# A change to a kernel

A Trainium2 kernel in raw Bass. Each change is traced through the code before it is run; then its result is given, and at the end why.

## The inputs

From the reference program:

~~~python
D_MODEL = 2048
BATCH = 1
SEQ = 256
DEPTH = 2
DEC_BATCH = 8
DEC_SEQ = 1
PAST_LEN = 2048
PAGE_SIZE = 128
RET_HEADS = 8
RET_HEAD_DIM = 128
RET_WIDTH = RET_HEADS * RET_HEAD_DIM
CONV_CH = D_MODEL - RET_WIDTH
MIX_WIDTH = RET_WIDTH + CONV_CH
CONV_K = 31
P_DIM = 256
RET_CHUNK = 128
ROPE_BASE = 10000.0
EPS = 1e-6
IN_COLS = 4 * RET_WIDTH + 3 * CONV_CH
SPLITS = (RET_WIDTH, 2 * RET_WIDTH, 3 * RET_WIDTH, 4 * RET_WIDTH,
          4 * RET_WIDTH + CONV_CH, 4 * RET_WIDTH + 2 * CONV_CH)
kernel_name = "hymba_retention_conformer_step"
_drawn_inputs = setup_inputs
def setup_inputs(seed: int = 0) -> dict:
    key = jax.random.key(seed)
    ks = jax.random.split(key, 24)
    f32 = jnp.float32
    nrm = lambda k, shape, s: jax.random.normal(k, shape, f32) * s
    gain = lambda k, shape: 1.0 + 0.02 * jax.random.normal(k, shape, f32)
    return {
        "x_prompt": nrm(ks[0], (BATCH, SEQ, D_MODEL), 1.0),
        "x_sample": nrm(ks[1], (DEC_BATCH, DEC_SEQ, D_MODEL), 1.0),
        "state_ret": nrm(ks[2], (DEPTH, DEC_BATCH, RET_HEADS, RET_HEAD_DIM, RET_HEAD_DIM), 0.05),
        "state_conv": nrm(ks[3], (DEPTH, DEC_BATCH, CONV_K - 1, CONV_CH), 0.5),
        "p_prompt": nrm(ks[4], (DEPTH, BATCH, SEQ, P_DIM), 1.0),
        "p_sample": nrm(ks[5], (DEPTH, DEC_BATCH, DEC_SEQ, P_DIM), 1.0),
        "w_in": nrm(ks[6], (DEPTH, D_MODEL, IN_COLS), D_MODEL ** -0.5),
        "w_out": nrm(ks[7], (DEPTH, MIX_WIDTH, D_MODEL), MIX_WIDTH ** -0.5),
        "g_ret": gain(ks[8], (DEPTH, RET_WIDTH)),
        "w_dw": nrm(ks[9], (DEPTH, CONV_K, CONV_CH), CONV_K ** -0.5),
        "b_dw": nrm(ks[10], (DEPTH, CONV_CH), 0.01),
        "g_cn": gain(ks[11], (DEPTH, CONV_CH)),
        "b_cn": nrm(ks[12], (DEPTH, CONV_CH), 0.01),
        "w_pw2": nrm(ks[13], (DEPTH, CONV_CH, CONV_CH), CONV_CH ** -0.5),
        "b_pw2": nrm(ks[14], (DEPTH, CONV_CH), 0.01),
        "g_pre": gain(ks[15], (DEPTH, D_MODEL)),
        "g_post": gain(ks[16], (DEPTH, D_MODEL)),
        "w_ple": nrm(ks[17], (DEPTH, P_DIM, D_MODEL), P_DIM ** -0.5),
        "g_ple": gain(ks[18], (DEPTH, D_MODEL)),
        "w_ple_gate": nrm(ks[19], (DEPTH, D_MODEL, D_MODEL), D_MODEL ** -0.5),
    }
def setup_inputs(seed=0):
    import zlib
    import numpy as np
    out = dict(_drawn_inputs(seed))
    spreads = {}
    factors = {'g_ret': 52.244,
     'b_dw': 4.937,
     'g_cn': 75.985,
     'b_cn': 151.718,
     'b_pw2': 103.993,
     'g_post': 8.339,
     'g_ple': 13.16}
    for name, (base, spread) in spreads.items():
        noise = np.random.default_rng([zlib.crc32(name.encode()), seed]).standard_normal(out[name].shape)
        drawn = base * np.exp(spread * noise) if base else spread * noise
        out[name] = __import__('jax').numpy.asarray(drawn.astype(out[name].dtype))
    for name, factor in factors.items():
        out[name] = (out[name] * factor).astype(out[name].dtype)
    return out
~~~

## The kernel

This version passes the check below. Parts that the changes do not touch are left out, as marked.

~~~python
import numpy as np
import concourse.bass as bass
from concourse import mybir
from contextlib import ExitStack
import itertools
F32 = mybir.dt.float32
F32R = mybir.dt.float32r
ACT = mybir.ActivationFunctionType
ALU = mybir.AluOpType
AX = mybir.AxisListType
P = 128
DEPTH, D_MODEL, SEQ, DEC, PAST = 2, 2048, 256, 8, 2048
HEADS, CONV, TAPS, P_DIM = 8, 1024, 31, 256
EPS = 1e-6
R = SEQ + DEC
KT = D_MODEL // P
CT = CONV // P
PT = P_DIM // P
PAD = TAPS - 1
# ... lines 20 to 27 stand in the diff
K_KDEC = K_SIN + R
K_GE = K_KDEC + 2 * HEADS
K_GAM = K_GE + 3 * HEADS
# ... lines 31 to 37 stand in the diff
    c[:, K_ID:K_ID + P] = np.eye(P)
    c[:, K_TRI:K_TRI + P] = np.triu(np.ones((P, P)))
    half = P // 2
    inv = (10000.0 ** -(np.arange(half) / half)).astype(np.float32)
# ... lines 42 to 48 left out
    for h in range(HEADS):
        for chunk in range(2):
            c[:, K_KDEC + 2 * h + chunk] = np.exp(-log_g[h] * (row + P * chunk)) * P ** -0.5
            c[:, K_GE + 3 * h + chunk] = EPS * np.exp(-2 * log_g[h] * (row + P * chunk))
        c[:, K_GE + 3 * h + 2] = EPS
        c[:, K_GAM + h] = np.exp(log_g[h])
# ... lines 55 to 61 stand in the diff
BANKS = 4
def bank_free_at(l, quad):
    return quad + (TILES // BANKS * l + 1)
def read_out_at(l, quad):
    return quad + (TILES // BANKS * l + 2)
class Signals:
    def __init__(self, nc):
# ... lines 69 to 76 left out
        self.scp_out = nc.alloc_semaphore("scp_out")
# ... lines 78 to 98 left out
        self.esq_used = nc.alloc_semaphore("esq_used")
# ... lines 100 to 113 left out
        self.tanh_ready = nc.alloc_semaphore("tanh_ready")
        self.u_ready = nc.alloc_semaphore("u_ready")
        self.ust_ready = nc.alloc_semaphore("ust_ready")
# ... lines 117 to 122 stand in the diff
        self.ln_squared = nc.alloc_semaphore("ln_squared")
        self.ln_scaled = nc.alloc_semaphore("ln_scaled")
        self.silu_ready = nc.alloc_semaphore("silu_ready")
# ... lines 126 to 152 left out
def build(nc, ctx, x_t, p_t, s_ret, s_conv, vecs_d, consts_d, w_in, w_pw, w_out, w_ple, w_gate,
          y_t, sp_out, scp_out, ss_out, scs_out):
    sb_at = {}
    cursor = [(nc.sbuf_base + 31) // 32 * 32]
    def sb(name, shape, dt=F32, at=None):
        size = int(np.prod(shape[1:])) * 4
        where = cursor[0] if at is None else at
        if at is None:
            cursor[0] = (cursor[0] + size + 31) // 32 * 32
        assert where + size <= nc.sbuf_usable_end, (name, where, size)
        sb_at[name] = (where, where + size)
        return nc.alloc_sbuf_tensor_at(name, shape, dt, offset=where)
# ... lines 165 to 167 left out
    a_hi = sb("a_hi", [P, KT, R], F32R)
    a_lo = sb("a_lo", [P, KT, R], F32R)
    b_hi = sb("b_hi", [P, KT, R], F32R)
    b_lo = sb("b_lo", [P, KT, R], F32R)
    c_buf = sb("c_buf", [P, CT, R], at=sb_at["b_hi"][0] + CT * R * 4)
    gc_buf = sb("gc_buf", [P, CT, R], at=sb_at["b_lo"][0] + CT * R * 4)
    c_lo = sb("c_lo", [P, CT, R], F32R, at=sb_at["c_buf"][0])
# ... lines 175 to 182 stand in the diff
    cst = sb("cst", [P, KW])
    ones = sb("ones", [P, P])
    ones_mean = sb("ones_mean", [P, P])
    r_x = sb("r_x", [P, R])
    r_t = sb("r_t", [P, R])
    acc = [sb(f"acc{i}", [P, R]) for i in range(2)]
# ... lines 189 to 193 left out
    m_buf = sb("m_buf", [P, KT, R], at=work)
    e_buf = sb("e_buf", [P, KT, R], at=sb_at["m_buf"][1])
    u_buf = sb("u_buf", [P, CT, UW], at=work)
    ln_sq = sb("ln_sq", [P, CT, R], at=work)
    c_hi = sb("c_hi", [P, CT, R], F32R, at=work)
    ust = sb("ust", [P, CT, TAPS, DEC], at=sb_at["u_buf"][1])
    s_new = sb("s_new", [P, DEC * P], at=sb_at["u_buf"][1])
    heads_at = sb_at["ust"][1]
    sprod = sb("sprod", [P, CT // 2, DEC, TAPS], at=heads_at)
# ... lines 203 to 221 left out
    cursor[0] = max(heads_end, sb_at["e_buf"][1])
    p_in = sb("p_in", [P, PT, R])
    assert sb_at["sprod"][1] <= sb_at["vbd"][1]
    def sm(name, at, n):
        return small[:, at:at + n]
# ... lines 227 to 236 left out
    accum_all = nc.alloc_psum_tensor("accum_all", [P, BANKS, 512], F32)
    ps = [nc.alloc_psum_tensor(f"ps{i}", [P, 512], F32) for i in range(BANKS, 8)]
    accum = [accum_all[:, b, :] for b in range(BANKS)]
# ... lines 240 to 244 left out
    acc_free = [nc.alloc_semaphore(f"acc_{b}_free") for b in range(BANKS)]
    ST_X, ST_LN, ST_M, ST_E = range(4)
    def stat_at(l, k):
        return 4 * l + k + 1
    def stat_bank(k):
# ... lines 250 to 255 stand in the diff
        return vecs[:, l, bass.ds(at, n)]
    def wide(ap, shape):
        return ap.unsqueeze(1).to_broadcast(shape)
# ... lines 259 to 262 left out
    def _(sp):
        def load(l, slab, j, src, first_row, first=False):
            if not first:
                sp.wait_ge(s.lo_ready, slab + (SLABS * l - 1))
            side = (SLABS * l + j) % RAW
            sp.dma_start(raw[:, side, :], src[bass.ds(first_row, P), :]).then_inc(raw_in[side], 16)
        def load_x(g):
            sp.dma_start(x[:, 4 * g:4 * g + 4, :], x_t[:, 4 * g:4 * g + 4, :]).then_inc(s.x_in[g], 16)
        for l in range(DEPTH):
            in_row = 56 * l
            for j in range(4):
                for g in {(0, 0): (0,), (0, 1): (1, 2, 3)}.get((l, j), ()):
                    load_x(g)
                load(l, S_C + j, j, w_in, P * (in_row + (40, 32)[j % 2] + j // 2), first=l == 0 and j < RAW)
            with sp.Fori(1, 4) as i:
                for j in range(4):
                    load(l, 4 * i + (S_C + j), j, w_in, P * (2 * i + (in_row + (40, 32)[j % 2] + j // 2)))
            with sp.Fori(0, HEADS) as h:
                for j in range(4):
                    load(l, 4 * h + (S_H + j), j, w_in, P * (h + (in_row + HEADS * j)))
            with sp.Fori(0, 2) as i:
                for j in range(4):
                    load(l, 4 * i + (S_G + j), j, w_in, P * (4 * i + (in_row + 48 + j)))
            for j in range(4):
                load(l, S_W + j, j, w_pw, P * (4 * l + j))
# ... lines 288 to 298 stand in the diff
        for i in range(4):
            sp.wait_ge(s.xnew, KT * (DEPTH - 1) + 4 * i + 4)
            sp.dma_start(y_t[:, 4 * i:4 * i + 4, :], x[:, 4 * i:4 * i + 4, :]).then_inc(s.y_out, 16)
        sp.wait_ge(s.state_out, 16 * HEADS * DEPTH)
        sp.wait_ge(s.sprompt_out, 16 * HEADS * DEPTH + 1)
        sp.wait_ge(s.scp_out, 16 * DEPTH)
# ... lines 305 to 307 left out
    def _(pe):
        def gemm(l, quad, bank, slab, j, at, k_tiles, operands, k_wait=None, among={}, fresh=True, weights=None):
            slot = (SLABS * l + j) % RING
            w_hi, w_lo = weights or (whi[:, slot, :], wlo[:, slot, :])
            pe.wait_ge(acc_free[bank], bank_free_at(l, quad))
            if fresh:
                pe.wait_ge(s.lo_ready, slab + (SLABS * l + 1))
            for k in range(k_tiles):
                if k_wait:
                    k_wait(k)
                if k in among:
                    among[k]()
                w = at + P * k
                hi, lo = operands(k)
                pe.matmul(accum[bank][:, 0:R], w_hi[:, w:w + P], hi, start=k == 0, stop=False)
                pe.matmul(accum[bank][:, 0:R], w_hi[:, w:w + P], lo, start=False, stop=False)
                mm = pe.matmul(accum[bank][:, 0:R], w_lo[:, w:w + P], hi, start=False, stop=k == k_tiles - 1)
            mm.then_inc(s.tile_done, 1)
        in_a = lambda k: (a_hi[:, k, :], a_lo[:, k, :])
        in_b = lambda k: (b_hi[:, k, :], b_lo[:, k, :])
        in_c = lambda k: (c_hi[:, k, :], c_lo[:, k, :])
        mixed = lambda k: in_b(k) if k < HEADS else in_a(k - HEADS)
        in_p = lambda k: in_a(CT + k)
        def stat_sum(l, k, *bufs):
            bank = stat_bank(k)
            for c, r in enumerate((0, P, R - P)):
                for n, buf in enumerate(bufs):
                    mm = pe.matmul(bank[:, c:c + 1], buf[:, r:r + P], ones[:, 0:1], start=n == 0,
                                   stop=n == len(bufs) - 1)
            mm.then_inc(s.sum_done, 1)
        def stat_bcast(l, k):
            pe.wait_ge(s.stat_rs, stat_at(l, k))
            bank = stat_bank(k)
            column = lambda c: rs[:, c:c + 1].to_broadcast([P, P])
            pe.matmul(bank[:, 0:P], column(0), ident, start=True, stop=True)
            pe.matmul(bank[:, P:2 * P], column(1), ident, start=True, stop=True)
            pe.matmul(bank[:, 2 * P:R], column(2), cst[:, K_ID + P - DEC:K_ID + P], start=True,
                      stop=True).then_inc(s.bcast_done, 1)
# ... lines 346 to 384 left out
        def three_tiles(l, tile, slab, operands, k_wait, behind):
            step = KT // H_GROUPS
            for g, t in itertools.product(range(H_GROUPS), range(3)):
                slot = (SLABS * l + slab + t) % RING
                if g == 0:
                    pe.wait_ge(acc_free[t], bank_free_at(l, tile // BANKS))
                    pe.wait_ge(s.lo_ready, slab + (SLABS * l + t + 1))
                if t == 0:
                    k_wait(g)
                for k in range(step * g, step * g + step):
                    w, out = slice(P * k, P * k + P), accum[t][:, 0:R]
                    hi, lo = operands(k)
                    pe.matmul(out, whi[:, slot, w], hi, start=k == 0, stop=False)
                    pe.matmul(out, whi[:, slot, w], lo, start=False, stop=False)
# ... lines 399 to 403 left out
        def head(l, h, prev, turn):
            for j in range(4):
                gemm(l, h + T_H // BANKS, j, 4 * h + (S_H + j), j, 0, KT, in_a)
# ... lines 407 to 410 left out
        def sum_x():
            if l:
                pe.wait_ge(s.xsq_used, KT * l)
                stat_sum(l, ST_X, acc[3 * l % 2])
# ... lines 415 to 417 left out
        for l in range(DEPTH):
            if l == 0:
                pe.wait_ge(s.consts_set, 1)
            for j in range(4):
                gemm(l, 0, j, S_C + j, j, 0, KT, in_a,
                     k_wait=(lambda k: pe.wait_ge(s.xin_ready, KT * l + k + 1)) if j == 0 else None,
                     among={1: {4 if l else 13: sum_x}, 2: {2 if l else 8: lambda: stat_bcast(l, ST_X)}}.get(j, {}))
            with pe.Fori(1, 4) as i:
                for j in range(4):
                    gemm(l, i, j, 4 * i + (S_C + j), j, 0, KT, in_a)
# ... lines 428 to 430 left out
            with pe.Fori(2, HEADS) as h:
                head(l, h, True, True)
            def mean_over_channels():
                pe.wait_ge(s.ln_summed, 2 * l + 1)
                pe.wait_ge(s.p_ready, HEADS * (l + 1))
                pe.matmul(ps_po[:, 0:R], ones_mean[:, :], acc[(3 * l + 1) % 2][:, :], start=True,
                          stop=True).then_inc(s.mean_done, 1)
            def variance_sum():
                pe.wait_ge(s.sprompt_ready, HEADS * (l + 1))
                pe.wait_ge(s.ln_summed, 2 * l + 2)
                stat_sum(l, ST_LN, acc[3 * l % 2])
# ... lines 442 to 448 stand in the diff
                gemm(l, (T_G + t) // BANKS, t % BANKS, S_G + t, t % 4, 0, KT, in_a, among=among.get(t, {}))
                if t == 0:
                    ret_turn(l, 6)
                    ret_scores(l, 7)
            for j in range(4):
                for e in range(2):
                    gemm(l, (T_W + 2 * j) // BANKS, (2 * j + e) % BANKS, S_W + j, j, e * CT * P, CT, in_c, fresh=e == 0,
# ... lines 456 to 459 left out
            for j in range(4):
                gemm(l, T_O // BANKS, j, S_O + j, j, 0, KT, mixed,
                     k_wait=(lambda k: pe.wait_ge(s.ret_ready, HEADS * l + k + 2) if k < HEADS
                             else pe.wait_ge(s.cout_ready, CT * l + k - HEADS + 1)) if j == 0 else None)
            with pe.Fori(1, 3) as i:
# ... lines 465 to 479 stand in the diff
                     weights=(pb_hi, pb_lo))
                if e == 0:
                    pe.wait_ge(s.msq_used, out_squares_used(l, KT - 1))
                    pe.wait_ge(s.msq_ready, KT * (l + 1))
                    stat_sum(l, ST_M, acc[(3 * l + 1) % 2], sq[:, (KT - 1) % 2, :])
                if e == 2:
                    stat_bcast(l, ST_M)
            def sum_e():
                pe.wait_ge(s.esq_used, PLE_HALF * (l + 1))
# ... lines 489 to 497 stand in the diff
    @block.scalar
    def _(act):
        def next_hi(l, body, j, tile):
            slot, side = (SLABS * l + j) % RING, (SLABS * l + j) % RAW
            act.wait_ge(raw_in[side], body * 32 + 16 * ((SLABS * l + j + 4) // RAW + 1))
            act.wait_ge(s.tile_done, tile_done_at(l, tile))
            nc.scalar.activation(whi[:, slot, :], raw[:, side, :], ACT.Copy).then_inc(s.hi_ready, 1)
        def conv_in(l, i):
            for j in range(4):
                ct = 2 * i + j // 2
                if j % 2 == 0:
                    next_hi(l, i, j, 4 * i + j)
                    act.wait_ge(acc_free[j], read_out_at(l, i))
                    nc.scalar.activation(tmp[2][:, :], tmp[0][:, :], ACT.Tanh, scale=0.5).then_inc(s.tanh_ready, 1)
                else:
                    next_hi(l, i, j, 4 * i + j)
# ... lines 514 to 537 left out
        def gate_silu(l, h):
            n = h + HEADS * l
            act.wait_ge(acc_free[3], read_out_at(l, h + (T_H // BANKS - 1)))
            act.wait_ge(s.rt_ready, n)
            nc.scalar.activation(sg[:, :], gz[:, :], ACT.Silu).then_inc(s.sg_ready, 1)
        def head(l, h, prev, turn):
# ... lines 544 to 546 left out
            act.wait_ge(s.tile_done, tile_done_at(l, 4 * h + T_H))
# ... lines 548 to 551 left out
            nc.scalar.activation(zw[64:P, 0, :], accum[0][0:64, 0:R], ACT.Copy).then_inc(acc_free[0], 1)
            if prev:
                ret_rows(l, h)
            next_hi(l, 4 + h, 0, 4 * h + T_H)
            act.wait_ge(s.tile_done, tile_done_at(l, 4 * h + (T_H + 1)))
            nc.scalar.activation(zs[:, 1, :], accum[1][:, 0:R], ACT.Copy)
            nc.scalar.activation(zw[0:64, 1, :], accum[1][64:P, 0:R], ACT.Copy)
            nc.scalar.activation(zw[64:P, 1, :], accum[1][0:64, 0:R], ACT.Copy).then_inc(acc_free[1], 1)
# ... lines 560 to 565 left out
            next_hi(l, 4 + h, 1, 4 * h + (T_H + 1))
            act.wait_ge(s.tile_done, tile_done_at(l, 4 * h + (T_H + 2)))
            nc.scalar.activation(vt[:, :], accum[2][:, 0:R], ACT.Copy).then_inc(acc_free[2], 1)
# ... lines 569 to 574 left out
            next_hi(l, 4 + h, 2, 4 * h + (T_H + 2))
            next_hi(l, 4 + h, 3, 4 * h + (T_H + 3))
# ... lines 577 to 597 left out
        def channel_silu(l, c):
            act.wait_ge(s.ln_scaled, 2 * l + 1 + c // 4)
            nc.scalar.activation(c_buf[:, c, :], c_buf[:, c, :], ACT.Silu, bias=vec(l, V_BCN + c),
# ... lines 601 to 608 left out
        for g in range(4):
            act.wait_ge(s.x_in[g], 16)
            for k in range(4 * g, 4 * g + 4):
                nc.scalar.activation(a_hi[:, k, :], x[:, k, :], ACT.Copy,
# ... lines 613 to 616 left out
        for g in range(4):
            nc.scalar.activation(e_buf[:, 4 * g:4 * g + 4, :], x[:, 4 * g:4 * g + 4, :],
                                 ACT.Square).then_inc(s.sq0_ready, 1)
        first_hi(2)
        first_hi(3)
        for l in range(DEPTH):
# ... lines 623 to 629 left out
            with act.Fori(0, 4) as i:
# ... lines 631 to 633 left out
            act.dma_start(scp_out[l, :, :, :], u_buf[:, :, SEQ:SEQ + PAD]).then_inc(s.scp_out, 16)
# ... lines 635 to 645 left out
            with act.Fori(2, HEADS) as h:
                head(l, h, True, True)
            for t in range(CT):
# ... lines 649 to 656 left out
                if t == 1:
                    act.wait_ge(s.ln_centered, l + 1)
                    act.wait_ge(s.scp_out, 16 * (l + 1))
                    nc.scalar.activation(ln_sq[:, :, :], c_buf[:, :, :], ACT.Square).then_inc(s.ln_squared, 1)
                act.wait_ge(acc_free[t % BANKS], read_out_at(l, (T_G + t) // BANKS))
# ... lines 662 to 669 left out
                next_hi(l, 12 + t // 4, t % 4, T_G + t)
                for part, c0, c1 in {4: ((0, 0, 2), (1, 2, 4)), 5: ((2, 4, 8),)}.get(t, ()):
# ... lines 672 to 674 left out
                    nc.scalar.activation(c_hi[:, c0:c1, :], c_buf[:, c0:c1, :], ACT.Copy).then_inc(s.chi_ready, 1)
            act.wait_ge(s.tile_done, tile_done_at(l, T_W - 1))
            act.wait_ge(s.p_in, 16 * (l + 1))
            nc.scalar.activation(a_hi[:, CT:CT + PT, :], p_in[:, :, :], ACT.Copy).then_inc(s.phi_ready, 1)
            for j in range(4):
                for e in range(2):
                    act.wait_ge(acc_free[(2 * j + e) % BANKS], read_out_at(l, (T_W + 2 * j) // BANKS))
                    nc.scalar.activation(a_hi[:, 2 * j + e, :], gc_buf[:, 2 * j + e, :],
                                         ACT.Copy).then_inc(s.cohi_ready, 1)
                next_hi(l, 14, j, T_W + 2 * j + 1)
# ... lines 685 to 688 left out
            def m_out(n, tile, bank):
                act.wait_ge(s.tile_done, tile_done_at(l, tile))
                act.wait_ge(s.msq_used, out_squares_used(l, n - 1))
                nc.scalar.activation(sq[:, bank % 2, :], accum[bank][:, 0:R], ACT.Square).then_inc(s.msq_ready, 1)
                nc.scalar.activation(rows(m_buf, n), accum[bank][:, 0:R], ACT.Copy,
                                     scale=vec(l, n + V_POST)).then_inc(acc_free[bank], 1)
            def e_out(pair):
# ... lines 696 to 705 stand in the diff
                if g == H_GROUPS // 2:
# ... lines 707 to 728 stand in the diff
            e_out(6)
            h_hi(1)
# ... lines 731 to 737 stand in the diff
                t = 4 * i + j
                act.wait_ge(s.tile_done, tile_done_at(l, t + T_T))
                if not isinstance(i, int) or t >= 2:
                    act.wait_ge(s.xnew, t + (KT * l - 1))
                nc.scalar.activation(tmp[j % 2][:, :], accum[j][:, 0:R], ACT.Tanh, scale=0.5).then_inc(acc_free[j], 1)
            def next_x(t, side):
                act.wait_ge(s.xnew, t + (KT * l + 1))
                if not isinstance(t, int) or t >= 2:
                    act.wait_ge(s.xsq_used, t + (KT * l - 1))
                nc.scalar.activation(rows(a_hi, t), rows(x, t), ACT.Copy,
                                     scale=vec(l + 1, t + V_PRE)).then_inc(s.xhi_ready, 1)
                nc.scalar.activation(sq[:, side, :], rows(x, t), ACT.Square).then_inc(s.xsq_ready, 1)
            def gate_hi(i, j):
                next_hi(l, i + (19 + (j + 1) // 4), (j + 1) % 4, 4 * i + (j + T_T))
# ... lines 752 to 756 left out
            with act.Fori(1, 3) as i:
# ... lines 758 to 774 left out
    def _(dve):
        v = nc.vector
        dw = lambda l, at: vecs[:, l, bass.ds(at + V_DW, 1)]
        def lo(l, body, j):
            slot, side = (SLABS * l + j) % RING, (SLABS * l + j) % RAW
            dve.wait_ge(s.hi_ready, body * 4 + (SLABS * l + j + 1))
            v.tensor_tensor(wlo[:, slot, :], raw[:, side, :], whi[:, slot, :].bitcast(F32),
                            ALU.subtract).then_inc(s.lo_ready, 1)
        def x_lo(l, t):
            dve.wait_ge(s.xhi_ready, t + (KT * l + 1))
            v.scalar_tensor_tensor(rows(a_lo, t), rows(x, t), vec(l, t + V_PRE), rows(a_hi, t).bitcast(F32),
                                   ALU.mult, ALU.subtract).then_inc(s.xin_ready, 1)
        def stat_scale(l, k, width):
            dve.wait_ge(s.sum_done, stat_at(l, k))
            v.tensor_scalar(st, stat_bank(k)[:, 0:3], 1.0 / width, EPS, ALU.mult, ALU.add).then_inc(s.stat_scaled, 1)
        def stat_read(l, k, dst, by=1.0):
            dve.wait_ge(s.bcast_done, stat_at(l, k))
            bank = stat_bank(k)
            v.tensor_scalar(dst[:, :], bank[:, 0:R], by, None, ALU.mult).then_inc(s.bcast_read, 1)
        def factors(l):
            at = 5 * l
# ... lines 796 to 800 left out
            dve.wait_ge(s.rfac_step, at + 4)
# ... lines 802 to 805 left out
        def conv_b(l, i, j):
            dve.wait_ge(s.tile_done, tile_done_at(l, 4 * i + j))
            v.tensor_tensor(tmp[0][:, :], accum[j][:, 0:R], r_x[:, :], ALU.mult).then_inc(acc_free[j], 1)
        def conv_a(l, i, j):
            dve.wait_ge(s.tile_done, tile_done_at(l, 4 * i + j))
            if l or not isinstance(i, int) or j > 1:
                dve.wait_ge(s.u_ready, 2 * i + j // 2 + CT * l)
            v.scalar_tensor_tensor(tmp[1][:, :], accum[j][:, 0:R], 0.5, r_x[:, :], ALU.mult,
                                   ALU.mult).then_inc(acc_free[j], 1)
        def conv_u(l, i, j):
            ct = 2 * i + j // 2
            dve.wait_ge(s.tanh_ready, ct + (CT * l + 1))
            dve.wait_ge(acc_free[j], read_out_at(l, i))
            v.scalar_tensor_tensor(u_flat[:, bass.ds(ct * UW + PAD, R)], tmp[2][:, :], 1.0, tmp[1][:, :], ALU.add,
                                   ALU.mult).then_inc(s.u_ready, 1)
        def taps(l, done, ct, k0, k1, first, last):
# ... lines 822 to 824 left out
            for m in range(first, last):
                src = u_flat[:, bass.ds(ct * UW + (k0 + m), SEQ)]
                w = dw(l, ct * TAPS + (k0 + m))
                if m == 0 and k0 == 0:
                    dve.wait_ge(s.u_ready, ct + (CT * l + 1))
                    v.tensor_scalar(even, src, w, vec(l, ct + V_BDW), ALU.mult, ALU.add).then_inc(s.tap_done, 1)
                elif m == 0:
                    dve.wait_ge(s.tap_done, done)
                    v.scalar_tensor_tensor(even, src, w, even, ALU.mult, ALU.add).then_inc(s.tap_done, 1)
                elif m == 1:
                    dve.wait_ge(s.tap_done, done + 1)
                    v.tensor_scalar(odd, src, w, None, ALU.mult).then_inc(s.tap_done, 1)
                else:
                    out = odd if m % 2 else even
                    dve.wait_ge(s.tap_done, done + (m - 1))
                    v.scalar_tensor_tensor(out, src, w, out, ALU.mult, ALU.add).then_inc(s.tap_done, 1)
            if last == k1 - k0:
                dve.wait_ge(s.tap_done, done + (k1 - k0))
                v.tensor_tensor(even, even, odd, ALU.add).then_inc(s.tap_done, 1)
        def sample_products(l, half):
            if half == 0:
# ... lines 846 to 849 left out
            c0, n = half * CT // 2, CT // 2
# ... lines 851 to 854 left out
        def sample_sums(l, half):
            dve.wait_ge(s.sconv_step, 5 * l + 2 * half + 1)
            n = CT // 2 * DEC
            v.tensor_reduce(r_t[:, half * n:half * n + n], sprod[:, :, :, :].rearrange("p c b k -> p (c b) k"), AX.X,
                            ALU.add).then_inc(s.sconv_step, 1)
            if half:
                dve.wait_ge(s.sconv_step, 5 * l + 4)
                bias = vecs[:, l, V_BDW:V_BDW + CT].unsqueeze(2).to_broadcast([P, CT, DEC])
                v.tensor_tensor(c_buf[:, :, SEQ:R], r_t[:, 0:CT * DEC].rearrange("p (c b) -> p c b", c=CT), bias,
                                ALU.add).then_inc(s.sconv_step, 1)
# ... lines 865 to 871 left out
        def ret_state(l, h):
# ... lines 873 to 876 left out
            v.scalar_tensor_tensor(s_new[:, 0:4 * P], s_new[:, 0:4 * P], gamma, ps_s0[:, :], ALU.mult, ALU.add)
            v.scalar_tensor_tensor(s_new[:, 4 * P:8 * P], s_new[:, 4 * P:8 * P], gamma, ps_s1[:, :], ALU.mult,
                                   ALU.add).then_inc(s.snew_ready, 1)
# ... lines 880 to 904 left out
        def head(l, h, prev, turn, beside):
# ... lines 906 to 912 left out
            lo(l, body, 0)
            dve.wait_ge(acc_free[1], read_out_at(l, h + T_H // BANKS))
# ... lines 915 to 921 left out
            v.tensor_tensor(qk[:, :, :], zs[:, :, :], zw[:, :, :], ALU.add).then_inc(s.rope_done, 1)
# ... lines 923 to 925 left out
            lo(l, body, 1)
            dve.wait_ge(acc_free[2], read_out_at(l, h + T_H // BANKS))
# ... lines 928 to 943 left out
            lo(l, body, 2)
            dve.wait_ge(s.tile_done, tile_done_at(l, 4 * h + (T_H + 3)))
            dve.wait_ge(s.sg_ready, n + 1)
            v.tensor_tensor(gz[:, :], accum[3][:, 0:R], r_x[:, :], ALU.mult).then_inc(acc_free[3], 1)
            lo(l, body, 3)
# ... lines 949 to 956 left out
        c_flat = c_buf[:, :, :].rearrange("p c r -> p (c r)")
        v.memset(small[:, :], 0.0).then_inc(s.small_set, 1)
        dve.wait_ge(s.small_set, 1)
        v.memset(minus_half, -0.5).then_inc(acc_free[0], 1)
        v.memset(r_x[:, 1:2], 0.0).then_inc(acc_free[1], 1)
        v.memset(r_x[:, 2:3], 0.0).then_inc(acc_free[2], 1)
# ... lines 963 to 970 left out
        v.memset(r_t[:, 3:4], 0.0).then_inc(acc_free[3], 1)
# ... lines 972 to 974 left out
        for g in range(4):
            for k in range(4 * g, 4 * g + 4):
                x_lo(0, k)
            if g == 0:
                lo(0, 0, 0)
        lo(0, 0, 1)
        for g in range(1, 4):
            dve.wait_ge(s.sq0_ready, g + 1)
            dve.wait_ge(s.sq0_added, g)
            v.tensor_tensor(e_buf[:, 0:4, :], e_buf[:, 0:4, :], e_buf[:, 4 * g:4 * g + 4, :],
                            ALU.add).then_inc(s.sq0_added, 1)
        lo(0, 0, 2)
        dve.wait_ge(s.consts_in, 16)
        for l in range(DEPTH):
# ... lines 989 to 991 left out
            stat_scale(l, ST_X, D_MODEL)
            lo(l, 0, 3)
            lo(l, 1, 0)
# ... lines 995 to 998 left out
            lo(l, 1, 1)
# ... lines 1000 to 1002 left out
            taps(l, 0, 0, 0, CONV_0, 0, CONV_0 // 2)
            lo(l, 1, 2)
            conv_a(l, 0, 3)
            lo(l, 1, 3)
            conv_u(l, 0, 3)
            taps(l, 0, 0, 0, CONV_0, CONV_0 // 2, CONV_0)
            seen = CONV_C + 1
            with dve.Fori(1, 4) as i:
                beside = parts(l, [((i - 1) * seen + (CONV_0 + 1), i, 0, CONV_C)])
                for j in range(4):
                    (conv_b, conv_a)[j % 2](l, i, j)
                    beside[j]()
                    lo(l, 1 + i, j)
                    if j % 2:
                        conv_u(l, i, j)
            at = [CONV_0 + 1 + 3 * seen]
            def segment(ct, k0, k1):
                at[0] += k1 - k0 + 1
                return (at[0] - (k1 - k0 + 1), ct, k0, k1)
            conv_0 = parts(l, [segment(0, CONV_0, CONV_H0)])
# ... lines 1023 to 1025 left out
            head(l, 1, True, False, parts(l, [segment(0, CONV_H0, TAPS), segment(1, CONV_C, TAPS),
                                              segment(2, CONV_C, TAPS)]))
            start, stride = at[0], TAPS + CONV_2 + 3
            with dve.Fori(0, 2) as i:
                first = start + i * stride
                head(l, 2 * i + 2, True, True, parts(l, [(first, i + 4, 0, CONV_1)]))
                head(l, 2 * i + 3, True, True, parts(l, [(first + (CONV_1 + 1), i + 4, CONV_1, TAPS),
                                                         (first + (TAPS + 2), i + 6, 0, CONV_2)]))
            at[0] += 2 * stride
# ... lines 1035 to 1043 stand in the diff
                    dve.wait_ge(s.gc_ready, CT * l + t)
                v.tensor_tensor(tmp[t % 2][:, :], accum[t % BANKS][:, 0:R], r_x[:, :],
                                ALU.mult).then_inc(acc_free[t % BANKS], 1)
# ... lines 1047 to 1053 stand in the diff
            v.tensor_tensor(c_buf[:, :, :], c_buf[:, :, :], wide(ps_po[:, 0:R], [P, CT, R]),
                            ALU.subtract).then_inc(s.ln_centered, 1)
            lo(l, 13, 0)
            ret_lo(l, 7)
# ... lines 1058 to 1064 stand in the diff
            lo(l, 13, 2)
            ret_stats(l, 8)
            gate_in(3)
            lo(l, 13, 3)
            dve.wait_ge(s.bcast_done, stat_at(l, ST_LN))
            for half in range(2):
                part = c_buf[:, 4 * half:4 * half + 4, :]
                v.tensor_tensor(part, part, wide(ps_tr[:, 0:R], [P, 4, R]), ALU.mult).then_inc(s.ln_scaled, 1)
            def c_low(part, c0, c1):
                dve.wait_ge(s.chi_ready, 3 * l + part + 1)
                v.tensor_tensor(c_lo[:, c0:c1, :], c_buf[:, c0:c1, :], c_hi[:, c0:c1, :].bitcast(F32),
# ... lines 1076 to 1078 left out
            lo(l, 14, 0)
            gate_in(5)
            lo(l, 14, 1)
# ... lines 1082 to 1086 left out
            lo(l, 14, 2)
            gate_in(7)
            dve.wait_ge(s.gc_ready, CT * (l + 1) + 1)
            for j in range(4):
                for e in range(2):
                    c = 2 * j + e
                    dve.wait_ge(s.tile_done, tile_done_at(l, T_W + c))
                    v.scalar_tensor_tensor(gc_buf[:, c, :], accum[c % BANKS][:, 0:R], vec(l, V_BPW + c),
                                           gc_buf[:, c, :], ALU.add, ALU.mult).then_inc(acc_free[c % BANKS], 1)
                    if e == 0 and j:
                        lo(l, 15, j - 1)
                if j == 0:
                    lo(l, 14, 3)
                    dve.wait_ge(s.phi_ready, l + 1)
                    v.tensor_tensor(a_lo[:, CT:CT + PT, :], p_in[:, :, :], a_hi[:, CT:CT + PT, :].bitcast(F32),
                                    ALU.subtract).then_inc(s.pin_ready, 1)
                for e in range(2):
                    c = 2 * j + e
                    dve.wait_ge(s.cohi_ready, CT * l + c + 1)
                    v.tensor_tensor(a_lo[:, c, :], gc_buf[:, c, :], a_hi[:, c, :].bitcast(F32),
                                    ALU.subtract).then_inc(s.cout_ready, 1)
            lo(l, 15, 3)
# ... lines 1109 to 1118 stand in the diff
            dve.wait_ge(s.bcast_read, spread_at(l, ST_M))
            group = lambda t, g: t[:, 2 * g:2 * g + 2, :]
            def scale_m(g):
                v.tensor_tensor(group(m_buf, g), group(m_buf, g), wide(r_t[:, :], [P, 2, R]),
                                ALU.mult).then_inc(s.h_step, 1)
            def add_m(g):
                dve.wait_ge(s.h_step, 2 * H_GROUPS * l + 2 * g + 1)
                v.tensor_tensor(group(x, g), group(x, g), group(m_buf, g), ALU.add).then_inc(s.h_step, 1)
            def h_lo(g):
                dve.wait_ge(s.hhi_ready, H_GROUPS * l + g + 1)
                v.tensor_tensor(group(b_lo, g), group(x, g), group(b_hi, g).bitcast(F32),
# ... lines 1130 to 1142 stand in the diff
                v.scalar_tensor_tensor(tmp[2 + side][:, :], tmp[side][:, :], 1.0, rows(e_buf, t), ALU.add,
                                       ALU.mult).then_inc(s.gate_step, 1)
            def gate_add(t, side):
                dve.wait_ge(s.gate_step, t + (KT * l + 1))
                v.scalar_tensor_tensor(rows(x, t), tmp[2 + side][:, :], vec(l, t + V_PLE), rows(x, t), ALU.mult,
                                       ALU.add).then_inc(s.xnew, 1)
            def gate_tiles(i, last_body=False):
# ... lines 1150 to 1152 left out
                for j in range(4):
                    t = 4 * i + j
                    gate_mul(t, i, j)
# ... lines 1156 to 1164 stand in the diff
            with dve.Fori(1, 3) as i:
                gate_tiles(i)
            gate_tiles(3, last_body=True)
            if not last:
                x_lo(l + 1, KT - 1)
                lo(l + 1, 0, 2)
    @block.gpsimd
    def _(pool):
        def add(buf, square, first, used):
            if first:
                nc.gpsimd.tensor_copy(buf, square).then_inc(used, 1)
            else:
                nc.gpsimd.tensor_tensor(buf, buf, square, ALU.add).then_inc(used, 1)
        def add_out(l, n):
            pool.wait_ge(s.msq_ready, KT * l + n + 1)
            pool.wait_ge(s.msq_used, out_squares_used(l, n))
            add(acc[(3 * l + 1) % 2][:, :], sq[:, n % 2, :], n == 0, s.msq_used)
        def add_ple(l, pair):
            tile = T_EA + 2 * pair if 2 * pair < PLE_HALF else T_EB + 2 * pair - PLE_HALF
# ... lines 1184 to 1190 stand in the diff
                pool.wait_ge(s.xsq_used, KT * l + n)
            add(acc[(3 * l + 1) % 2][:, :], sq[:, n % 2, :], n == 0, s.xsq_used)
        def root(l, k):
# ... lines 1194 to 1201 left out
        for l in range(DEPTH):
# ... lines 1203 to 1207 left out
            with pool.Fori(0, HEADS - 1) as h:
# ... lines 1209 to 1211 left out
            pool.wait_ge(s.mean_done, l + 1)
            pool.wait_ge(s.sum_done, stat_at(l, ST_LN))
            for n in range(OUT_FIRST):
# ... lines 1215 to 1224 stand in the diff
                    add_x(l, n)
def kernel(x_prompt, x_sample, state_ret, state_conv, p_prompt, p_sample, w_in, w_out, g_ret, w_dw,
           b_dw, g_cn, b_cn, w_pw2, b_pw2, g_pre, g_post, w_ple, g_ple, w_ple_gate):
    import concourse.bacc as bacc
# ... lines 1229 to 1238 left out
    a = {k: np.asarray(w) for k, w in dict(
        x_prompt=x_prompt, x_sample=x_sample, state_ret=state_ret, state_conv=state_conv, p_prompt=p_prompt,
        p_sample=p_sample, w_in=w_in, w_out=w_out, g_ret=g_ret, w_dw=w_dw, b_dw=b_dw, g_cn=g_cn, b_cn=b_cn,
# ... lines 1242 to 1248 left out
    ins = {
# ... lines 1250 to 1257 left out
        "w_out": slabs(a["w_out"], KT, 1),
        "w_ple": slabs(a["w_ple"], PT, 8),
        "w_gate": slabs(a["w_ple_gate"], KT, 1),
    }
    outs = {
        "y_t": (P, KT, R),
        "sp_out": (DEPTH * HEADS * P, P),
        "scp_out": (DEPTH, P, CT, PAD),
# ... lines 1266 to 1275 left out
    y = got["y_t"].transpose(2, 1, 0).reshape(R, D_MODEL)
    new_states = got["ss_out"].reshape(DEPTH, HEADS, P, DEC, P).transpose(0, 3, 1, 2, 4)
    conv_prompt = got["scp_out"].transpose(0, 3, 2, 1).reshape(DEPTH, 1, PAD, CONV)
    conv_sample = got["scs_out"].reshape(DEPTH, P, CT, PAD, DEC).transpose(0, 4, 3, 2, 1).reshape(DEPTH, DEC, PAD, CONV)
    return (y[:SEQ].reshape(1, SEQ, D_MODEL), y[SEQ:].reshape(DEC, 1, D_MODEL),
            got["sp_out"].reshape(DEPTH, 1, HEADS, P, P), conv_prompt, new_states, conv_sample)
~~~

## The check

Each version is built for the chip and then run in the instruction-level simulator with its race detector on. The run must end, and the outputs must be finite and agree with the reference within bounds. A version can fail by a data race, a semaphore race, a deadlock, NaN or inf, wrong values, a read of memory that it has not written, or a refusal by the build. The simulator fills memory that was never written with NaN and refuses most reads of bytes that still belong to an earlier tile.

## Change 1, to the kernel above

~~~diff
--- before.py
+++ after.py
@@ -20,8 +20,8 @@
 UW = PAD + R
 SLAB = KT * P
 RING, RAW = 4, 2
-T_C, T_H, T_G, T_W, T_O, T_EA, T_M, T_EB, T_T, TILES = 0, 16, 48, 56, 64, 78, 86, 88, 96, 112
-S_C, S_H, S_G, S_W, S_O, S_EA, S_M, S_T, SLABS = 0, 16, 48, 56, 60, 74, 75, 77, 93
+T_C, T_H, T_G, T_W, T_O, T_EA, T_M, T_EB, T_T, TILES = 0, 16, 48, 56, 64, 76, 84, 88, 96, 112
+S_C, S_H, S_G, S_W, S_O, S_EA, S_M, S_T, SLABS = 0, 16, 48, 56, 60, 72, 73, 77, 93
 V_PRE, V_POST, V_PLE, V_RET, V_BDW, V_GCN, V_BCN, V_BPW, V_DW = 0, 16, 32, 48, 56, 64, 72, 80, 88
 VW = V_DW + CT * TAPS
 K_ID, K_TRI, K_COS, K_SIN = 0, P, 2 * P, 2 * P + R
@@ -31,7 +31,7 @@
 K_END = K_GAM + HEADS
 K_MASK = K_END + HEADS
 KW = K_MASK + DEC
-CONV_0, CONV_H0, CONV_C, CONV_1, CONV_2, CONV_3 = 12, 25, 20, 22, 13, 27
+CONV_0, CONV_H0, CONV_C, CONV_1, CONV_2, CONV_3 = 12, 19, 26, 22, 13, 29
 TAPS_DONE = CT * TAPS + 3 + 3 * 2 + 2 * 2 + 3 + 2
 def constants():
     c = np.zeros((P, KW), np.float32)
@@ -55,7 +55,7 @@
         c[:, K_END + h] = np.exp(log_g[h] * (SEQ - 1))
     c[:, K_MASK:K_MASK + DEC] = (row[:, None] % DEC) == np.arange(DEC)[None, :]
     return c
-OUT_FIRST, PLE_HALF = 14, 8
+OUT_FIRST, PLE_HALF = 12, 8
 H_GROUPS = 8
 def tile_done_at(l, t):
     return t + (TILES * l + 1)
@@ -117,6 +117,7 @@
         self.tap_done = nc.alloc_semaphore("tap_done")
         self.sconv_step = nc.alloc_semaphore("sconv_step")
         self.gc_ready = nc.alloc_semaphore("gc_ready")
+        self.ln_step = nc.alloc_semaphore("ln_step")
         self.ln_summed = nc.alloc_semaphore("ln_summed")
         self.mean_done = nc.alloc_semaphore("mean_done")
         self.ln_centered = nc.alloc_semaphore("ln_centered")
@@ -175,8 +176,8 @@
     pb_hi = sb("pb_hi", [P, SLAB], F32R, at=sb_at["c_buf"][0])
     pb_raw = sb("pb_raw", [P, SLAB], at=sb_at["gc_buf"][0])
     pb_lo = sb("pb_lo", [P, SLAB], F32R, at=sb_at["gc_buf"][0])
-    e_sq = sb("e_sq", [P, 2, 2, R], at=sb_at["a_lo"][0] + (CT + PT) * R * 4)
-    e_sum = sb("e_sum", [P, 2, R], at=sb_at["e_sq"][1])
+    e_sq = [sb(f"e_sq{i}", [P, 2, 2, R], at=sb_at[a][0] + (CT + PT) * R * 4) for i, a in enumerate(("a_lo", "a_hi"))]
+    e_sum = sb("e_sum", [P, 2, R], at=sb_at["e_sq0"][1])
     assert sb_at["e_sum"][1] <= sb_at["a_lo"][1]
     x = sb("x", [P, KT, R])
     vecs = sb("vecs", [P, DEPTH, VW])
@@ -250,6 +251,8 @@
         return ps_tr if k == ST_LN else ps_po
     def spread_at(l, k):
         return 3 * l + {ST_X: 1, ST_M: 2, ST_E: 3}[k]
+    def e_square(pair):
+        return e_sq[pair // 2 % 2 if 2 * pair >= PLE_HALF else 0][:, pair % 2, :, :]
     def out_squares_used(l, n):
         return n + ((KT - 1) * l + 2)
     def vec(l, at, n=1):
@@ -288,11 +291,9 @@
             with sp.Fori(0, 3) as i:
                 for j in range(4):
                     load(l, 4 * i + (S_O + j), j, w_out, P * (4 * i + (16 * l + j)))
-            load(l, S_O + 12, S_O + 12, w_out, P * (16 * l + 12))
-            load(l, S_O + 13, S_O + 13, w_out, P * (16 * l + 13))
             load(l, S_EA, S_EA, w_ple, P * (2 * l))
-            load(l, S_M, S_M, w_out, P * (16 * l + 14))
-            load(l, S_M + 1, S_M + 1, w_out, P * (16 * l + 15))
+            for j in range(4):
+                load(l, S_M + j, S_M + j, w_out, P * (16 * l + OUT_FIRST + j))
             with sp.Fori(0, 4) as i:
                 for j in range(4):
                     load(l, 4 * i + (S_T + j), S_T + j, w_gate, P * (4 * i + (16 * l + j)))
@@ -442,7 +443,7 @@
             def last_values():
                 pe.wait_ge(s.ln_centered, l + 1)
                 ret_values(l, 7)
-            among = {1: {12: mean_over_channels}, 2: {2: last_values},
+            among = {1: {12: mean_over_channels}, 2: {5: last_values},
                      3: {2: lambda: ret_samples(l, 7), 8: variance_sum},
                      4: {9: lambda: stat_bcast(l, ST_LN), 14: lambda: ret_turn(l, 7)}}
             for t in range(CT):
@@ -465,15 +466,12 @@
                 for j in range(4):
                     gemm(l, i + T_O // BANKS, j, 4 * i + (S_O + j), j, 0, KT, mixed)
             def out_tile(n, tile):
-                gemm(l, tile // BANKS, tile % BANKS, S_O + tile - T_O if n < OUT_FIRST else S_M + n - OUT_FIRST,
-                     S_O + tile - T_O if n < OUT_FIRST else S_M + n - OUT_FIRST, 0, KT, mixed)
-            out_tile(12, T_O + 12)
-            out_tile(13, T_O + 13)
+                gemm(l, tile // BANKS, tile % BANKS, S_M + n - OUT_FIRST, S_M + n - OUT_FIRST, 0, KT, mixed)
             pe.wait_ge(s.pin_ready, l + 1)
             for e in range(PLE_HALF):
                 gemm(l, (T_EA + e) // BANKS, (T_EA + e) % BANKS, S_EA, S_EA, e * PT * P, PT, in_p, fresh=e == 0)
-            out_tile(14, T_M)
-            out_tile(15, T_M + 1)
+            for n in range(OUT_FIRST, KT):
+                out_tile(n, T_M + n - OUT_FIRST)
             pe.wait_ge(s.pblo_ready, l + 1)
             for e in range(PLE_HALF):
                 gemm(l, (T_EB + e) // BANKS, (T_EB + e) % BANKS, 0, 0, e * PT * P, PT, in_p, fresh=False,
@@ -489,9 +487,12 @@
                 pe.wait_ge(s.bcast_read, spread_at(l, ST_M))
                 stat_sum(l, ST_E, e_sum[:, 0, :], e_sum[:, 1, :])
             three_tiles(l, T_T, S_T, in_b, lambda g: pe.wait_ge(s.h_ready, H_GROUPS * l + g + 1),
-                        {5: sum_e, 7: lambda: stat_bcast(l, ST_E)})
-            gemm(l, T_T // BANKS, 3, S_T + 3, S_T + 3, 0, KT, in_b)
-            with pe.Fori(1, 4) as i:
+                        {})
+            gemm(l, T_T // BANKS, 3, S_T + 3, S_T + 3, 0, KT, in_b, among={7: sum_e})
+            for j in range(4):
+                gemm(l, 1 + T_T // BANKS, j, 4 + S_T + j, S_T + j, 0, KT, in_b,
+                     among={4: lambda: stat_bcast(l, ST_E)} if j == 0 else {})
+            with pe.Fori(2, 4) as i:
                 for j in range(4):
                     gemm(l, i + T_T // BANKS, j, 4 * i + (S_T + j), S_T + j, 0, KT, in_b)
             pe.wait_ge(s.bcast_read, spread_at(l, ST_E))
@@ -696,10 +697,10 @@
                 tile = T_EA + 2 * pair if 2 * pair < PLE_HALF else T_EB + 2 * pair - PLE_HALF
                 bank = tile % BANKS
                 act.wait_ge(s.tile_done, tile_done_at(l, tile + 1))
-                if pair >= 2:
-                    act.wait_ge(s.esq_used, PLE_HALF * l + pair - 1)
+                if 2 <= pair < PLE_HALF // 2 + 2:
+                    act.wait_ge(s.esq_used, PLE_HALF * l + min(pair - 1, PLE_HALF // 2))
                 both = accum_all[:, bank:bank + 2, 0:R]
-                nc.scalar.activation(e_sq[:, pair % 2, :, :], both, ACT.Square).then_inc(acc_free[bank + 1], 1)
+                nc.scalar.activation(e_square(pair), both, ACT.Square).then_inc(acc_free[bank + 1], 1)
                 nc.scalar.activation(e_buf[:, 2 * pair:2 * pair + 2, :], both, ACT.Copy).then_inc(acc_free[bank], 1)
             def h_hi(g):
                 act.wait_ge(s.h_step, 2 * H_GROUPS * l + 2 * g + 2)
@@ -707,22 +708,26 @@
                     act.wait_ge(s.tile_done, tile_done_at(l, T_T - 1))
                 nc.scalar.activation(b_hi[:, 2 * g:2 * g + 2, :], x[:, 2 * g:2 * g + 2, :],
                                      ACT.Copy).then_inc(s.hhi_ready, 1)
-            with act.Fori(0, 3) as i:
+            with act.Fori(0, 2) as i:
                 for j in range(4):
                     m_out(4 * i + j, 4 * i + (T_O + j), j)
                     next_hi(l, 15 + i, j, 4 * i + (T_O + j))
+            for j in range(4):
+                m_out(8 + j, 8 + T_O + j, j)
+                if j < 3:
+                    next_hi(l, 17, j, 8 + T_O + j)
+            e_out(0)
+            e_out(1)
+            next_hi(l, 17, 3, T_O + OUT_FIRST - 1)
+            e_out(2)
+            e_out(3)
+            next_hi(l, 18, 0, T_EA + PLE_HALF - 1)
             act.wait_ge(s.pb_in, 16 * (l + 1))
             nc.scalar.activation(pb_hi[:, :], pb_raw[:, :], ACT.Copy).then_inc(s.pbhi_ready, 1)
-            m_out(12, T_O + 12, 0)
-            next_hi(l, 18, 0, T_O + 12)
-            m_out(13, T_O + 13, 1)
-            for pair in range(4):
-                e_out(pair)
-            next_hi(l, 18, 1, T_O + 13)
-            next_hi(l, 18, 2, T_EA + PLE_HALF - 1)
-            m_out(14, T_M, 2)
-            next_hi(l, 18, 3, T_M)
-            m_out(15, T_M + 1, 3)
+            for n in range(OUT_FIRST, KT):
+                m_out(n, T_M + n - OUT_FIRST, n - OUT_FIRST)
+                if n < KT - 1:
+                    next_hi(l, 18, n - OUT_FIRST + 1, T_M + n - OUT_FIRST)
             e_out(4)
             e_out(5)
             h_hi(0)
@@ -731,7 +736,7 @@
             e_out(7)
             h_hi(2)
             h_hi(3)
-            next_hi(l, 19, 0, T_M + 1)
+            next_hi(l, 19, 0, T_EB - 1)
             for g in range(4, H_GROUPS):
                 h_hi(g)
             def gate_tanh(i, j):
@@ -1035,9 +1040,13 @@
             head(l, 6, True, True, parts(l, [segment(3, CONV_C, TAPS), segment(6, CONV_2, CONV_3)]))
             head(l, 7, True, True, parts(l, [segment(6, CONV_3, TAPS), segment(7, CONV_2, TAPS)]))
             assert at[0] == TAPS_DONE
-            def channel_sum(src, dst):
-                v.tensor_reduce(dst[:, :], src[:, :, :].rearrange("p c r -> p r c"), AX.X,
-                                ALU.add).then_inc(s.ln_summed, 1)
+            def channel_sum(src, half, dst, n):
+                step = 4 * l + 2 * n
+                v.tensor_tensor(half[:, 0:4, :], src[:, 0:4, :], src[:, 4:8, :], ALU.add).then_inc(s.ln_step, 1)
+                dve.wait_ge(s.ln_step, step + 1)
+                v.tensor_tensor(half[:, 0:2, :], half[:, 0:2, :], half[:, 2:4, :], ALU.add).then_inc(s.ln_step, 1)
+                dve.wait_ge(s.ln_step, step + 2)
+                v.tensor_tensor(dst[:, :], half[:, 0, :], half[:, 1, :], ALU.add).then_inc(s.ln_summed, 1)
             def gate_in(t):
                 dve.wait_ge(s.tile_done, tile_done_at(l, T_G + t))
                 if t >= 2:
@@ -1047,7 +1056,8 @@
             ret_gate(l, 7)
             dve.wait_ge(s.tap_done, TAPS_DONE * (l + 1))
             dve.wait_ge(s.sconv_step, 5 * (l + 1))
-            channel_sum(c_buf, acc[(3 * l + 1) % 2])
+            dve.wait_ge(s.scp_out, 16 * (l + 1))
+            channel_sum(c_buf, ln_sq, acc[(3 * l + 1) % 2], 0)
             gate_in(0)
             ret_scores(l, 8)
             dve.wait_ge(s.mean_done, l + 1)
@@ -1058,7 +1068,7 @@
             gate_in(1)
             ret_state(l, 8)
             dve.wait_ge(s.ln_squared, l + 1)
-            channel_sum(ln_sq, acc[3 * l % 2])
+            channel_sum(ln_sq, ln_sq, acc[3 * l % 2], 1)
             lo(l, 13, 1)
             gate_in(2)
             stat_scale(l, ST_LN, CONV)
@@ -1109,10 +1119,11 @@
             with dve.Fori(0, 3) as i:
                 for j in range(4):
                     lo(l, 16 + i, j)
+            lo(l, 19, 0)
             dve.wait_ge(s.pbhi_ready, l + 1)
             v.tensor_tensor(pb_lo[:, :], pb_raw[:, :], pb_hi[:, :].bitcast(F32),
                             ALU.subtract).then_inc(s.pblo_ready, 1)
-            for j in range(4):
+            for j in range(1, 4):
                 lo(l, 19, j)
             stat_scale(l, ST_M, D_MODEL)
             stat_read(l, ST_M, r_t)
@@ -1130,13 +1141,20 @@
                                 ALU.subtract).then_inc(s.h_ready, 1)
             for g in range(H_GROUPS):
                 if g == H_GROUPS - 1:
-                    dve.wait_ge(acc_free[(T_M + 1) % BANKS], read_out_at(l, (T_M + 1) // BANKS))
+                    dve.wait_ge(acc_free[(T_EB - 1) % BANKS], read_out_at(l, (T_EB - 1) // BANKS))
                 scale_m(g)
                 if g:
                     h_lo(g - 1)
                 add_m(g)
             h_lo(H_GROUPS - 1)
             lo(l, 20, 0)
+            for pair in range(4, PLE_HALF):
+                tile = T_EB + 2 * pair - PLE_HALF
+                dve.wait_ge(acc_free[tile % BANKS + 1], read_out_at(l, tile // BANKS))
+                dve.wait_ge(s.esq_used, PLE_HALF * l + pair)
+                v.tensor_tensor(e_sum[:, :, :], e_sum[:, :, :], e_square(pair), ALU.add).then_inc(s.esq_used, 1)
+            lo(l, 20, 1)
+            stat_scale(l, ST_E, D_MODEL)
             def gate_mul(t, i, j):
                 side = j % 2
                 dve.wait_ge(acc_free[j], read_out_at(l, i + T_T // BANKS))
@@ -1156,9 +1174,10 @@
                     gate_add(t, j % 2)
                     if not last and (not isinstance(i, int) or t):
                         x_lo(l + 1, t - 1)
+                    if isinstance(i, int) and i == 0 and j == 0:
+                        continue
                     if not last_body or (j < 2 and not last):
                         lo(l, i + (20 + (j + 1) // 4), (j + 1) % 4)
-            stat_scale(l, ST_E, D_MODEL)
             stat_read(l, ST_E, r_t, 0.5)
             dve.wait_ge(s.bcast_read, spread_at(l, ST_E))
             gate_tiles(0)
@@ -1184,7 +1203,7 @@
             pool.wait_ge(acc_free[tile % BANKS + 1], read_out_at(l, tile // BANKS))
             if pair:
                 pool.wait_ge(s.esq_used, PLE_HALF * l + pair)
-            add(e_sum[:, :, :], e_sq[:, pair % 2, :, :], pair == 0, s.esq_used)
+            add(e_sum[:, :, :], e_square(pair), pair == 0, s.esq_used)
         def add_x(l, n):
             pool.wait_ge(s.xsq_ready, KT * l + n + 1)
             if n:
@@ -1215,10 +1234,9 @@
                 add_out(l, n)
             for pair in range(4):
                 add_ple(l, pair)
-            add_out(l, OUT_FIRST)
+            for n in range(OUT_FIRST, KT - 1):
+                add_out(l, n)
             root(l, ST_M)
-            for pair in range(4, PLE_HALF):
-                add_ple(l, pair)
             root(l, ST_E)
             if l < DEPTH - 1:
                 for n in range(KT):
~~~

### Trace

1. The diff in order:
 - Constants: T_EA 76, T_M 84, S_EA 72, S_M 73..76; tap split points move; OUT_FIRST 12.
 - New semaphore `ln_step`.
 - `e_sq` becomes two buffers, in a_lo and a_hi at tile 10; `e_square(pair)` selects.
 - SP: slabs 72 (w_ple), then 73..76 (w_out 12..15).
 - PE: `last_values` at k=5; output tiles 12..15 after the EA tiles; `sum_e` in tile 99, the ST_E broadcast in tile 100.
 - ACT: new order of `m_out`, `e_out`, `next_hi`.
 - DVE: `channel_sum` as a tree of adds through ln_sq; `lo(l, 19, 0)` before pb_lo; pairs 4..7 summed here; `lo(l, 20, 1)` and `stat_scale(ST_E)` moved ahead.
 - Pool: pairs 4..7 removed, `add_out` 12..14 before `root(ST_M)`.

2. Tile and slab numbers. Out tiles 64..75, EA 76..83, M 84..87, EB 88..95, T 96..111. Each block starts at bank 0. `out_tile` gives slabs 73..76 for tiles 84..87, and SP loads rows 12..15 in that order. Closed.

3. Do ACT's `next_hi` calls follow slab order without overwriting a live slot? `next_hi(l, body, j)` makes slab 4·body+j+4. Fori(0,2) gives 64..71. Body 17, j 0..2 gives 72, 73, 74 after tiles 72, 73, 74, which used slabs 68, 69, 70. Then 75 after tile 75, 76 after tile 83 (last reader of slab 72), 77, 78, 79 after tiles 84, 85, 86, and 80 after T_EB-1 = 87 (slab 76). For slab 76, l=0, the raw wait is 18·32+16·3 = 624 = 39·16, and slab 76 is the 39th on side 0. Layer 1 adds 93 in slot and side alike. Closed.

4. DVE's `lo` order: Fori gives 64..75, then `lo(l, 19, 0)` = 76, pb_lo, 77..79, 80 by `lo(l, 20, 0)`, 81 by `lo(l, 20, 1)`. `gate_tiles(0)` skips j=0 by `continue` and goes on with 82. No slab is missing or doubled. SP's `lo_ready` wait for slab n asks for slab n-2's low part, always earlier in this order.

5. Deadlock in the output phase? PE tile 76 needs slab 72, made after `m_out(8)`. `e_out(2)` waits esq_used 8l+1 and `e_out(3)` 8l+2, both from Pool's pairs 0 and 1, which follow `add_out` 0..11, all fed by `m_out` calls already issued. Slab 76 then appears and PE has 73..76 for tiles 84..87. `pbhi_ready` comes before `m_out(12)`, and pb_lo releases tile 88. The pb_in load is left out of view.

6. msq_used. `m_out(n)` waits n+1+15l, which is `add_out(n-2)` done if `add_out(n)`'s own threshold n+2+15l is its start value. `m_out(14)` needs `add_out(12)`, which follows pair 3 on Pool; pair 3's squares come before. PE waits 17+15l after 15 adds, n = 0..14, as before. Parity of sq is n%2, and bank n-12 has the same parity. Closed.

7. PSUM: `e_out` frees bank+1 at the Square while the Copy still reads both banks. Can PE overwrite bank+1 early? PE always starts the even bank's tile first, and it waits `acc_free[bank]`, incremented by the Copy. After EA the M tiles start at bank 0; in `three_tiles` t=0 precedes t=1, and t=2 precedes the j=3 gemm. Closed.

8. `e_square`. Pairs 0..5 use e_sq0 by parity; pairs 6 and 7 have pair//2%2 = 1 and use e_sq1. ACT's waits: pair 4 waits esq 8l+3 (pair 2 read), pair 5 waits 8l+4 (pair 3 read), pairs 6 and 7 none. e_sq1 covers a_hi tiles 10..13. Who else reads them? `mixed` reads a_hi 0..7, `in_p` reads 8 and 9; the full `in_a` ended with tile 55, behind the tile_done waits. The next writer is `next_x(10)`, after `xnew`, which follows DVE's ST_E read. e_sum occupies a_lo tiles 14 and 15 exactly, so the assert holds.

9. esq_used with two incrementers. Pool adds 1..4 and DVE 5..8. DVE waits `PLE_HALF * l + pair` (8l+4 first), so it starts after Pool's last. Pool's next increment, layer 1, comes after `root(ST_E)`, whose statistic PE summed only past `sum_e`'s wait for 8(l+1). Each DVE add also waits `acc_free[tile % BANKS + 1]`: pair 4 is tile 88, bank 1, quad 22, the Square's increment. e_sum read-after-write on DVE is covered by the esq wait per pair.

10. Are m_buf rows 12 and 13 written before `scale_m(6)`, whose group wait stands only at g=7? Their Copies increment `acc_free[0]` and `acc_free[1]`; PE tiles 88 and 89 wait for those, and the ST_M broadcast comes after e=2. Row 14 is covered by tile 90, and row 15 by the g=7 wait on bank 3, quad 21. Closed.

11. Gate phase cycle? DVE's `lo(l, 20, 1)` needs slab 81's high part, hence tile 96 done, which needs h_ready 8; all `h_lo` precede it. The first two tanh calls have no `xnew` wait. The body placing gate_hi is left out, but gate_hi(0,0) needs only tile 96 and slab 81's raw load. PE tile 99 needs slab 80 (done) and at k=7 esq 8(l+1), summed before `lo(l, 20, 1)`. PE tile 100 needs slab 81 and `acc_free[0]` from tanh 0, then at k=4 the rsqrt from Pool; DVE's `stat_scale` precedes its wait for the broadcast. Tile 101 needs slab 82, after gate tile 1. No cycle. `sum_e` still waits for bcast_read of ST_M before it writes ps_po.

12. `channel_sum`, first call, writes ln_sq over u_buf. Readers of u_buf: taps (`tap_done` wait), ACT's Copies into ust, which the sample products wait for by `ust_ready` (`sconv_step` wait), the scp DMA (`scp_out` ≥ 16(l+1), one DMA a layer, full count, which the Trainium skill's DMA page requires). All three are waited before the write. ACT's Square into ln_sq waits ln_centered, which follows mean_done, which follows ln_summed 2l+1. The second call works in place after ln_squared; ln_step thresholds are 4l+1, 4l+2, then 4l+3, 4l+4, against four increments per layer. Each dependent add has its wait, needed because that skill's VectorE page says DRAIN does not make a same-engine read safe. c_hi's write follows ln_scaled, behind the variance sum.

13. `last_values` at k=5 of tile 2: centring needs mean_done from tile 1 and gate_in(0), both earlier. No cycle.

14. Tap splits. Segments chain: channel 0 is 0-12-19-31, channels 1..3 0-26-31, channel 6 0-13-29-31. The count of segments is unchanged, so TAPS_DONE holds. Segment (6,29,31) has m = 0 and 1, so odd is written before the final add. How `parts` divides short segments is left out.

15. Weighing: no fault is found. The riskiest new access is the early write of ln_sq over u_buf, closed by `dve.wait_ge(s.scp_out, 16 * (l + 1))` with the tap and sconv waits; next is e_sq1 in a_hi, closed by the xnew chain. The forecast is a pass.

Verdict before the run: it passes the check (chance of passing: 87 in 100).

### Result

The version passed the check.

## Why change 1 passed

A near version deadlocked:

~~~text
DeadlockException: Deadlock detected!
simulate(): machine quiescent with 24 timeline(s) still parked — deadlock:
  core 0 I-10627: parked on SemWait { wait: SyncWait { sync_type: semaphore, id: 139, ant_name: Some("sum_done"), wait_mode: sem_ge_imm, wait_value: Some(4), wait_reg: None }, receive_overhead_ns: 7 }
  core 0 I-13304: parked on SemWait { wait: SyncWait { sync_type: semaphore, id: 140, ant_name: Some("stat_scaled"), wait_mode: sem_ge_imm, wait_value: Some(4), wait_reg: None }, receive_overhead_ns: 35 }
[cut]
~~~

From that version to this one:

~~~diff
--- before.py
+++ after.py
@@ -489,7 +489,9 @@
             three_tiles(l, T_T, S_T, in_b, lambda g: pe.wait_ge(s.h_ready, H_GROUPS * l + g + 1),
                         {})
-            gemm(l, T_T // BANKS, 3, S_T + 3, S_T + 3, 0, KT, in_b,
-                 among={2: sum_e, 14: lambda: stat_bcast(l, ST_E)})
-            with pe.Fori(1, 4) as i:
+            gemm(l, T_T // BANKS, 3, S_T + 3, S_T + 3, 0, KT, in_b, among={7: sum_e})
+            for j in range(4):
+                gemm(l, 1 + T_T // BANKS, j, 4 + S_T + j, S_T + j, 0, KT, in_b,
+                     among={4: lambda: stat_bcast(l, ST_E)} if j == 0 else {})
+            with pe.Fori(2, 4) as i:
                 for j in range(4):
                     gemm(l, i + T_T // BANKS, j, 4 * i + (S_T + j), S_T + j, 0, KT, in_b)
@@ -1146,4 +1148,5 @@
                 add_m(g)
             h_lo(H_GROUPS - 1)
+            lo(l, 20, 0)
             for pair in range(4, PLE_HALF):
                 tile = T_EB + 2 * pair - PLE_HALF
@@ -1151,7 +1154,6 @@
                 dve.wait_ge(s.esq_used, PLE_HALF * l + pair)
                 v.tensor_tensor(e_sum[:, :, :], e_sum[:, :, :], e_square(pair), ALU.add).then_inc(s.esq_used, 1)
+            lo(l, 20, 1)
             stat_scale(l, ST_E, D_MODEL)
-            lo(l, 20, 0)
-            lo(l, 20, 1)
             def gate_mul(t, i, j):
                 side = j % 2
~~~

The change moves the last four pair sums of the ST_E statistic from Pool onto DVE, and moves `sum_e` and its broadcast from tiles 96 to 98 into tiles 99 and 100. This tightens a two-way exchange between DVE and PE. `sum_e` sits inside the gemm of tile 99 (`among={7: sum_e}`). That gemm first waits on `lo_ready` for slab 80 (`S_T + 3`). The low part of slab 80 comes from `lo(l, 20, 0)`, which now stands ahead of `stat_scale(l, ST_E, D_MODEL)`.

In the near version `stat_scale` came first. For l = 0 it waits on `sum_done` for 4·0 + 3 + 1 = 4, the value printed for I-10627, which is therefore likely DVE's `stat_scale`. PE could not reach `sum_e` without slab 80, and DVE could not make slab 80 before `sum_done` 4. The parked wait on `stat_scaled` 4 (I-13304) is likely Pool's `root(l, ST_E)`, a consequence.

The broadcast now sits at k = 4 of tile 100, which needs slab 81. `lo(l, 20, 1)` makes it before `stat_read` waits, and slab 82 is first needed by tile 101. The deciding rule comes from the code: on one in-order queue, a wait must not precede the instruction that its own signal depends on.

On a chip. No chip run of this version is shown, and a pass in the simulator leaves that open.

The trace in hindsight. The forecast was right. Step 11 decided it: "PE tile 99 needs slab 80 (done)". The near version made the low part of that slab only after `stat_scale`, and there it locked. Step 4 supplies the order of the `lo` calls. Steps 5, 11, 13 and 14 lean partly on left-out lines: the pb_in load, the body that places `gate_hi`, the ACT and PE retention work, and how `parts` splits a short segment. The pass settles these for the simulator only.

To carry over. When a reduction is moved onto an engine that also prepares weights, list which slab each PE tile hosting the sum or the broadcast waits for, and check that the engine makes that slab before it waits for that sum or broadcast.
